# Two-layer dual-stream transformer block with latent, neighborhood and retention attention

A Trainium2 kernel in Tile, and a series of changes to it. Each change is traced through the code, then its result is given.

The kernel runs `DEPTH = 2` layers over 512 main tokens and 256 context tokens, each with three attention branches, a gated mix, a norm, a feed-forward part in eight steps `j`, and a second norm. Most matmul operands are split into a high and a low part, and `mm3` adds three products in PSUM; ScalarE and VectorE move results to SBUF, while GpSimd takes some SBUF elementwise work. Tiles come from tagged pools such as `dbl` (30 slots), `sgl` (13), `graw` (1) and the PSUM banks `pd` (3). Background work is written as Python generators: `Fill` and `Pending` decide where their instructions fall in program order, and the tile framework derives the semaphores from that order. A `layer_norm` generator advances one `yield` per `pend.step()`, and layer 0's main-token result passes to layer 1 through the DRAM tiles `xd`.

## The inputs

The reference program's inputs, by name, type and shape:

~~~text
x: float32 [1, 512, 1024]
c: float32 [1, 1024]
ctx: float32 [1, 256, 1024]
c_ctx: float32 [1024]
w_ada: float32 [2, 1024, 6144]
b_ada: float32 [2, 6144]
w_in: float32 [2, 1024, 7200]
ret_log_decay: float32 [2, 2, 4]
ret_gn_gain: float32 [2, 512]
na_rpb: float32 [2, 8, 15, 31]
mla_q_norm: float32 [2, 256]
mla_w_qup: float32 [2, 256, 768]
mla_kv_norm: float32 [2, 256]
mla_w_kvup: float32 [2, 256, 1024]
w_branch_ret: float32 [2, 512, 1024]
w_branch_na: float32 [2, 512, 1024]
w_branch_mla: float32 [2, 512, 1024]
w_out: float32 [2, 1024, 1024]
w_ff1: float32 [2, 1024, 4096]
w_ff2: float32 [2, 4096, 1024]
ln_gain: float32 [2, 2, 1024]
ln_bias: float32 [2, 2, 1024]
~~~

## The kernel

This version passes the check below. Parts that the changes do not touch are left out, as marked.

~~~python
import math
from contextlib import ExitStack
import concourse.bass as bass
import concourse.tile as tile
from concourse import mybir
from concourse._compat import with_exitstack
F32 = mybir.dt.float32
F32R = mybir.dt.float32r
BF16 = mybir.dt.bfloat16
AF = mybir.ActivationFunctionType
ALU = mybir.AluOpType
AX = mybir.AxisListType.X
PSUM = bass.MemoryType.PSUM
DEPTH = 2
D = 1024
KT = D // 128
NX = 512
NZ = 256
GW = 64
EPS = 1e-5
ALPHA = (2 * DEPTH) ** 0.25
NEG = -1.0e30
MLA_SCALE = 96.0 ** -0.5
N_DBL = 30
N_SGL = 13
N_PT = 2
N_FT = 3
N_IDLE = 16
N_PIN = 38
OPEN_SPARE = True
OPEN_W = 1024
OPEN_ACT = True
N_W = 3
W_DVE = 512
PACE = (0.12, 0.2, 0.3, 0.4, 1.0, 0.05)
WANT = ((4.0, 2.0, 6.0, 8.0), (4.0, 2.0, 6.0, 8.0))
RET_LAGS = ((0, 1, 3), (0, 1, 3))
class Units:
    def __init__(self):
        self.index = {}
        self.blocks = []
    def add(self, key, block):
        self.index[key] = len(self.blocks)
        self.blocks.append(block)
OFF = {}
# ... lines 46 to 67 left out
def pack_weights(inp):
    import numpy as np
    idx = unit_index()
    out = np.zeros((len(idx), 128, 1024), np.float32)
    def fm(w):
        k = w.shape[0] // 128
        return w.reshape(k, 128, w.shape[1]).transpose(1, 0, 2).reshape(128, -1)
    swap = np.concatenate([np.arange(16, 32), np.arange(16)])
    for l in range(DEPTH):
        wi, wa = inp["w_in"][l], inp["w_ada"][l]
        def put(key, block):
            out[idx[(l,) + key], :, : block.shape[1]] = block
        for c in range(48):
# ... lines 81 to 114 left out
SP_BADA, SP_GN, SP_QN, SP_KN, SP_LNG, SP_LNB, SP_LD = 0, 48, 52, 54, 56, 72, 88
SP_N = 96
# ... lines 117 to 119 left out
    def col(v):
        return v.reshape(-1, 128).T
# ... lines 122 to 130 left out
NA_START = (0, 8, 24, 32)
# ... lines 132 to 144 left out
TAB_N = 9
# ... lines 146 to 174 left out
class Fill:
    def __init__(self):
        self.urgent = []
        self.jobs = []
        self.credit = 0.0
        self.after = None
    def step(self):
        for queue in (self.urgent, self.jobs):
            while queue:
                c = next(queue[0], None)
                if c is not None:
                    if self.after:
                        self.after(c)
                    return c
                queue.pop(0)
        return None
    def feed(self, want):
        self.credit += want
        while self.credit > 0:
            c = self.step()
            if c is None:
                self.credit = 0.0
                return
            self.credit -= c
    def finish(self, gen):
        if gen in self.urgent:
            self.urgent.remove(gen)
        for _ in gen:
            pass
    def rest(self):
        while self.step() is not None:
            pass
class Pending:
    def __init__(self):
        self.queue = []
        self.late = []
    def add(self, gen):
        self.queue.append(gen)
    def step(self):
        for queue in (self.queue, self.late):
            while queue:
                if next(queue[0], "end") != "end":
                    return
                queue.pop(0)
    def urgent(self):
        while self.queue:
            self.step()
    def rest(self):
        while self.queue or self.late:
            self.step()
def cost(columns):
    return columns / 2400.0
@with_exitstack
def block_kernel(ctx, tc, xT, zT, cond, wu, sp, bias, tab, out):
    nc = tc.nc
    IDX = unit_index()
    const = ctx.enter_context(tc.tile_pool(name="const", bufs=1))
    dbls = ctx.enter_context(tc.tile_pool(name="dbls", bufs=N_DBL))
    sgls = ctx.enter_context(tc.tile_pool(name="sgls", bufs=N_SGL))
    pts_ = ctx.enter_context(tc.tile_pool(name="pts", bufs=N_PT))
    fts = ctx.enter_context(tc.tile_pool(name="fts", bufs=N_FT))
    wraw = ctx.enter_context(tc.tile_pool(name="wraw", bufs=3))
    graw = ctx.enter_context(tc.tile_pool(name="graw", bufs=1))
    wsp = ctx.enter_context(tc.tile_pool(name="wsp", bufs=N_W))
    small = ctx.enter_context(tc.tile_pool(name="small", bufs=4))
    dram = ctx.enter_context(tc.tile_pool(name="dram", bufs=1, space=bass.MemoryType.DRAM))
    ps_d = ctx.enter_context(tc.tile_pool(name="ps_d", bufs=3, space=PSUM))
    ps_s = ctx.enter_context(tc.tile_pool(name="ps_s", bufs=1, space=PSUM))
    ps_t = ctx.enter_context(tc.tile_pool(name="ps_t", bufs=1, space=PSUM))
    ps_o = ctx.enter_context(tc.tile_pool(name="ps_o", bufs=1, space=PSUM))
# ... lines 245 to 248 left out
    def dbl(s="d"):
        return dbls.tile([128, 1024], F32, tag="dbl", name=nm(s))
    def sgl(s="s"):
        return sgls.tile([128, 512], F32, tag="sgl", name=nm(s))
    def ft(s="f"):
        return fts.tile([128, 512], F32, tag="ft", name=nm(s))
    def bank_d():
        return ps_d.tile([128, 512], F32, tag="pd", name=nm("pd"))
    def bank_s():
        return ps_s.tile([128, 1024], F32, tag="pss", name=nm("pss"))
    def bank_t():
        return ps_t.tile([128, 1024], F32, tag="pst", name=nm("pst"))
    def bank_o():
        return ps_o.tile([128, 512], F32, tag="pso", name=nm("pso"))
    class Turns:
        def __init__(self, alloc):
            self.alloc, self.left = alloc, []
# ... lines 266 to 270 left out
    def tiny(n=4):
        return small.tile([128, 8], F32, tag="tiny", bufs=12, name=nm("tiny"))[:, :n]
    def R(ap):
        return ap.bitcast(F32R)
    act, dve, pool, pe, sync = nc.scalar, nc.vector, nc.gpsimd, nc.tensor, nc.sync
    fill, pend = Fill(), Pending()
    def hi_of(dst, src, scale=1.0):
        act.activation(R(dst), src, AF.Copy, scale=scale)
    def lo_of(dst, src, hi, eng=None):
        (eng or dve).tensor_tensor(R(dst), src, hi, op=ALU.subtract)
    pins = [N_PIN]
    def fetch_in(dst, src):
        i = sync.dma_start(dst, src)
        if pins[0] > 0:
            pins[0] -= 1
            tc.keep_in_program_order(i)
    spt = []
    for l in range(DEPTH):
        t = const.tile([128, SP_N], F32, name=f"sp{l}")
        sync.dma_start(t, sp[l])
        spt.append(t)
    ctab = const.tile([128, 136], F32, name="ctab")
    sync.dma_start(ctab, tab[7, :, :136])
    ident = ctab[:, :128]
    half = const.tile([128, 4], F32, name="half")
    dve.memset(half, -0.5)
    ones = const.tile([128, 1], F32, name="ones")
    dve.memset(ones, 1.0 / D)
    def load(*key, spare=False):
        raw = dbl("wraw") if spare else wraw.tile([128, 1024], F32, tag="wraw", name=nm("wraw"))
        fetch_in(raw, wu[IDX[key]])
        return raw
    def weight(*key, own=False, spare=False, w_dve=W_DVE):
        raw = load(*key, spare=spare)
        if own:
            w = (dbl("w"), dbl("w"))
        else:
            t = wsp.tile([128, 2, 1024], F32, tag="wsp", name=nm("wsp"))
            w = (t[:, 0], t[:, 1])
        hi_of(w[0], raw)
        for eng, cols in ((dve, slice(0, w_dve)), (pool, slice(w_dve, 1024))):
            if cols.start < cols.stop:
                lo_of(w[1][:, cols], raw[:, cols], w[0][:, cols], eng)
        return w
    def mm3(ps, a, b, start, stop):
        pe.matmul(ps, R(a[0]), R(b[0]), start=start, stop=False)
        pe.matmul(ps, R(a[0]), R(b[1]), start=False, stop=False)
        pe.matmul(ps, R(a[1]), R(b[0]), start=False, stop=stop)
    def cut(pair, cols):
        return (pair[0][:, cols], pair[1][:, cols])
    def fm(ps, w, off, h, ks, nk):
        for k in ks:
            o = off + 128 * k
            mm3(ps, cut(w, slice(o, o + 128)), h[k], k == 0, k == nk - 1)
    def fm_groups(w, off, groups, nk):
        r = []
        for h, n in groups:
            p = bank_d()[:, :n]
            fm(p, w, off, h, range(nk), nk)
            r.append(p)
        return r
    mods = [const.tile([128, 48, 2], F32, name=f"mod{l}") for l in range(DEPTH)]
    MOD_ADJUST = ((0, 1), (1, 1), (0, 0.5 / ALPHA), (0, 1), (1, 1), (0, 1.0 / ALPHA))
    def conditioning():
        ts = [pts_.tile([128, 1536], F32, tag="pt", name=nm("cond")) for _ in range(2)]
# ... lines 336 to 341 left out
        return [t[:, :D] for t in ts] + [ts[0][:, D:].bitcast(BF16)]
    def modulation(l, c, raw, cs, pinned=False, shared=()):
        for t in shared:
            h = dbl("prod")
# ... lines 346 to 356 left out
    class Paced:
        def __init__(self, gen):
            self.gen, self.credit = gen, 0.0
        def step(self, rate):
            self.credit += rate
            while self.credit >= 1.0:
                self.credit -= 1.0
                next(self.gen, None)
        def rest(self):
            for _ in self.gen:
                pass
    def modulations(units, cs):
        def fetch(u):
            t = graw.tile([128, 1024], F32, tag="graw", name=nm("graw"))
# ... lines 371 to 375 left out
        for i, u in enumerate(units):
# ... lines 377 to 379 left out
            yield
    def mod(l, kind, f, tok):
        return mods[l][:, 8 * kind + f, tok : tok + 1]
    def halves(t, n):
        return [t[:, i * n : (i + 1) * n] for i in range(t.shape[-1] // n)]
    def new_operand(n, nk):
        if n == 512:
            return [tuple(halves(dbl("op"), 512)) for _ in range(nk)]
        if nk == 1:
            return [tuple(halves(sgl("op"), 256))]
        r = []
        for _ in range(nk // 2):
            a = halves(dbl("op"), 256)
            r += [(a[0], a[1]), (a[2], a[3])]
        return r
    def new_tiles(n, nk):
        r = []
        while len(r) < nk:
            r += halves(dbl("t"), n)
        return r[:nk]
    def split_into(pair, src, eng=None):
        hi_of(pair[0], src)
        lo_of(pair[1], src, pair[0], eng)
    def affine_split(pair, src, scale, shift, eng, by_act=False):
        t = sgl("mh")[:, : src.shape[-1]]
        if by_act:
            act.activation(t, src, AF.Identity, scale=scale, bias=shift)
        else:
            dve.tensor_scalar(t, src, scale, shift, op0=ALU.mult, op1=ALU.add)
        act.activation(R(pair[0]), src, AF.Identity, scale=scale, bias=shift)
        lo_of(pair[1], t, pair[0], eng)
    def transposed(src, nkt, ps):
# ... lines 412 to 414 left out
        t = pts_.tile([128, 1536], F32, tag="pt", name=nm("pt"))[:, : 256 * nkt].rearrange("p (k q) -> p k q", q=256)
# ... lines 416 to 419 left out
        return [t[:, k] for k in range(nkt)]
    def soft(p, src, nmax, scale):
        s = tiny(2)
        act.activation(p, src, AF.Exp, bias=nmax, scale=scale, accum_out=s[:, 0:1])
# ... lines 424 to 434 left out
    def fold(y, t, odd):
# ... lines 436 to 439 left out
        pool.tensor_tensor(y[a : a + 64], t[a : a + 64], s[a : a + 64], op=ALU.add)
    def v_tile(dst, ps, hd):
        n = ps.shape[-1] // hd
        v = ps.rearrange("p (h d) -> p h d", d=hd)
        d = dst[:, : 2 * hd * n].rearrange("p (h t d) -> p h t d", h=n, t=2)
        hi_of(d[:, :, 0], v)
        lo_of(d[:, :, 1], v, d[:, :, 0])
    def token_major(ps, lhs, ws, nk_unit, nk):
        for k in range(nk):
            w = ws[k // nk_unit]
# ... lines 450 to 454 left out
    def tok_tiles(h, n):
        def one(i):
            return lambda k: cut(h[k], slice(128 * i, 128 * i + 128))
        return [one(i) for i in range(n // 128)]
    def plain_item(get, pst, finish):
        st = {}
        def s0():
            scores, st["v"] = get()
            sps = st["s"]()
            for i in range(2):
                scores(sps[:, 256 * i : 256 * i + 256], i)
            m = tiny(2)
            dve.tensor_reduce(m, sps.rearrange("p (i n) -> p i n", i=2), AX, ALU.max, negate=True)
            p = st["p"] = sgl("p")
            for i in range(2):
                soft(p[:, 256 * i : 256 * i + 256], sps[:, 256 * i : 256 * i + 256], m[:, i : i + 1], 1.0)
        def s1():
            st["pt"] = transposed(st["p"], 4, pst())
        def s2():
            o = bank_o()
            for i in range(2):
                weighted(o[:, 256 * i : 256 * i + 256], st["v"], st["pt"][2 * i : 2 * i + 2])
            t = sgl("tz")[:, :256]
            gather_o(t.rearrange("p (b q) -> p b q", q=128), o, 2)
            finish(t)
        return st, (s0, s1, s2)
    def pipeline(items, lags, want, tick=None):
        n = len(items)
        for t in range(n + lags[-1]):
# ... lines 484 to 487 left out
            if tick:
                tick(t)
    def token_sums(cols):
        ps = bank_o()
        for terms, c in cols:
# ... lines 493 to 498 left out
    class Normed:
        def __init__(self, l, gain, n, banks):
            self.g = [spt[l][:, gain + i : gain + i + 1] for i in range(2)]
            self.n = n
            self.raw = [sgl("pr")[:, :n] for _ in range(2)]
            self.sq = [sgl("sq")[:, :n] for _ in range(2)]
            for i in range(2):
                act.activation(self.raw[i], banks[i], AF.Copy)
                act.activation(self.sq[i], banks[i], AF.Square)
        def sums(self):
            nt = self.n // 128
            ss = token_sums([([q[:, 128 * i : 128 * i + 128] for q in self.sq], i) for i in range(nt)])
            self.rs = tiny(nt)
            dve.tensor_scalar(self.rs, ss[:, :nt], D / 256.0, EPS, op0=ALU.mult, op1=ALU.add)
            pool.tensor_tensor(self.rs, self.rs, half[:, 0:1].broadcast_to([128, nt]), op=ALU.pow)
        def result(self):
            ps = bank_d()[:, : self.n]
            spread(ps, 0, self.rs, self.n)
            o = new_operand(self.n, 2)
            for i in range(2):
                dve.scalar_tensor_tensor(self.raw[i], self.raw[i], self.g[i], ps, ALU.mult, ALU.mult)
                split_into(o[i], self.raw[i])
            return o
    def mla(l, hx, hz, need, qn, kn, kr, res, want, ahead):
        qtab, ktab = sgl("qtab"), sgl("ktab")
        sync.dma_start(qtab, tab[2])
        sync.dma_start(ktab, tab[3])
        ys = [[dram.tile([128, n], F32, name=f"my{l}_{i}_{n}") for i in range(4)] for n in ((NX, NZ) if need else (NX,))]
        res.extend(ys)
        krd = [dram.tile([32, 1024], F32, name=f"kr{l}_{i}") for i in range(2)]
        lhss = tok_tiles(kn[0], NX) + tok_tiles(kn[1], NZ)
        state = {}
        def prep_rope():
            krx, krz = new_operand(NX, 1)[0], new_operand(NZ, 1)[0]
            ps, pz = kr or fm_groups(weight(l, "pkr", 0), 0, [(hx, NX), (hz, NZ)], KT)
            t = sgl("kr")
            dve.tensor_tensor(t[64:128], ps[64:128], ktab[64:128], op=ALU.mult)
            t2 = sgl("kr2")
            act.activation(t2[64:96], t[96:128], AF.Copy)
            pool.tensor_tensor(t[64:96], t[64:96], t2[64:96], op=ALU.add)
            split_into([x[64:96] for x in krx], t[64:96])
            split_into([x[64:96] for x in krz], pz[64:96])
            for i in range(2):
                sync.dma_start(krd[0][:, 512 * i : 512 * i + 512], krx[i][64:96])
                for o in range(2):
                    sync.dma_start(krd[1][:, 512 * o + 256 * i : 512 * o + 256 * i + 256], krz[i][64:96])
        def fetch_values(hg):
            t = state["vw"] = sgl("vw")
            fetch_in(t, wu[IDX[l, "vup", hg]][:, :512])
        def prep_values(hg):
            vup = halves(dbl("vw"), 512)
            split_into(vup, state["vw"])
            vs = new_tiles(512, 6)
            for i0 in range(0, 6, 2):
                ps = bank_d()
                for i in range(2):
                    p = ps[:, 256 * i : 256 * i + 256]
                    token_major(p, lhss[i0 + i], [vup], 2, 2)
                    v_tile(vs[i0 + i], p, 64)
                yield cost(12 * 256)
            state["v", hg] = vs
        def fetch_pair(pair):
            t = state["w", pair] = graw.tile([128, 1024], F32, tag="graw", name=nm("wpair"))
            fetch_in(t[:, :512], wu[IDX[l, "qup", pair // 2]][:, 512 * (pair % 2) : 512 * (pair % 2) + 512])
            fetch_in(t[:, 512:768], wu[IDX[l, "kup", 0]][:, 256 * pair : 256 * pair + 256])
        def split_weight(raw):
            w = sgl("wp")
            w = (w[:, :256], w[:, 256:])
            split_into(w, raw)
            return w
        def prep_keys(pair):
            kup = split_weight(state["w", pair][:, 512:768])
            yield 0.0
            ts = [dbl("k") for _ in range(3)]
            for t, d in zip(ts, (krd[0], krd[0], krd[1])):
                sync.dma_start(t[64:96], d)
            kx2 = [tuple(halves(t, 512)) for t in ts[:2]]
            a = halves(ts[2], 256)
            kz2 = [(a[0], a[1]), (a[2], a[3])]
            for src, dst2 in zip(fm_groups(kup, 0, [(kn[0], NX), (kn[1], NZ)], 2), (kx2, kz2)):
                hi_of(dst2[0][0][0:64], src[0:64])
                lo_of(dst2[0][1][0:64], src[0:64], dst2[0][0][0:64])
                t = sgl("kt")[:, : src.shape[-1]]
                act.activation(t[0:64], src[64:128], AF.Copy)
                hi_of(dst2[1][0][0:64], t[0:64])
                lo_of(dst2[1][1][0:64], t[0:64], dst2[1][0][0:64])
            state["k", pair] = (kx2, kz2)
            yield cost(6 * 768)
        def prep_query(head):
            qup = split_weight(state["w", head // 2][:, 256 * (head % 2) : 256 * (head % 2) + 256])
            if head % 2 and head < 7:
                fetch_pair(head // 2 + 1)
            yield 0.0
            pq = fm_groups(qup, 0, [(qn[0], NX)] + ([(qn[1], NZ)] if need else []), 2)
            qx, qz = new_operand(NX, 1)[0], None
            t = sgl("q")
            dve.tensor_tensor(t, pq[0], qtab, op=ALU.mult)
            t2 = sgl("q2")
            act.activation(t2[64:96], t[96:128], AF.Copy)
            pool.tensor_tensor(t[64:96], t[64:96], t2[64:96], op=ALU.add)
            hi_of(qx[0][0:96], t[0:96])
            lo_of(qx[1][0:96], t[0:96], qx[0][0:96])
            if need:
                qz = new_operand(NZ, 1)[0]
                t = sgl("qz")[:, :NZ]
                act.activation(t[0:96], pq[1][0:96], AF.Copy, scale=MLA_SCALE)
                hi_of(qz[0][0:96], t[0:96])
                lo_of(qz[1][0:96], t[0:96], qz[0][0:96])
            state["q", head] = (qx, qz)
            yield cost(6 * (768 if need else 512))
# ... lines 609 to 624 left out
        def done(head, g, t):
            odd = head % 2
            if not odd:
                state["y", g] = sgl("my")[:, : t.shape[-1]]
            y = state["y", g]
            fold(y, t, odd)
            if odd:
                sync.dma_start(ys[g][head // 2], y)
# ... lines 633 to 649 left out
            def s1():
                st["pt"] = transposed(st["p"], 6, bank_t())
# ... lines 652 to 664 left out
        def z_item(head):
            def get():
                qz = state["q", head][1]
                kz = state["k", head // 2][1][head % 2]
                vh = [v[:, 128 * (head % 4) : 128 * (head % 4) + 128] for v in state["v", head // 4]]
                return (lambda ps, i: scores(ps, qz, kz, i)), vh[4:6]
            st, stages = plain_item(get, bank_t, lambda t: done(head, 1, t))
            st["s"] = lambda: bank_s()[:, :512]
            return stages
        fetch_values(0)
        fetch_pair(0)
        jobs[0] = [prep_keys(0), prep_query(0)]
        prep_rope()
        for g in jobs[0]:
            next(g)
        fill.feed(want)
        for _ in prep_values(0):
            pass
        fill.feed(want)
        for g in jobs[0]:
            fill.finish(g)
        fill.feed(want)
        items = []
        for head in range(8):
            items += [x_item(head, i) for i in range(4)] + ([z_item(head)] if need else [])
        def tick(t):
            if t == len(items) // 2 - 4:
                fetch_values(1)
            if t == len(items) // 2 + 1:
                for _ in prep_values(1):
                    pass
        pipeline(items, (0, 1, 2), want, tick)
    class Natten:
        def __init__(self, l, hx, hz, need, res):
            self.l, self.hx, self.hz, self.need = l, hx, hz, need
            self.ys = [[dram.tile([128, n], F32, name=f"ny{l}_{i}_{n}") for i in range(4)]
                       for n in ((NX, NZ) if need else (NX,))]
            res.extend(self.ys)
            self.state = {}
            self.jobs = {}
            self.bank = Turns(bank_s)
            self.bank_t = Turns(bank_t)
        def values(self, hg):
            l = self.l
            lhss = tok_tiles(self.hx, NX) + tok_tiles(self.hz, NZ)
            wv = [weight(l, "nv", hg, j) for j in range(2)]
            vd = dram.tile([NX, 512], F32, name=f"vd{l}_{hg}")
# ... lines 712 to 726 left out
            self.state["v", hg] = (vx, vz)
        def stacked(self, dst, src, scale, view, query):
            xs, low = dst
            for o, x in enumerate(xs):
# ... lines 731 to 734 left out
                if not query:
                    pool.tensor_copy(R(x[q]), x[r])
        def project(self, name, pair, scale, zneed):
            w = weight(self.l, name, pair)
            query = name == "nq"
# ... lines 740 to 754 left out
        def pair_jobs(self, pair):
            return [self.project("nk", pair, 1.0, True), self.project("nq", pair, 0.125, self.need)]
        def start(self):
            t = graw.tile([128, 1024], F32, tag="graw", name=nm("zbias"))
# ... lines 759 to 766 left out
        def load_bias(self, n):
            if n < 32:
                head, b = divmod(n, 4)
                i = sync.dma_start(self.zbias[n % 2][:, :256], bias[self.l, head, b // 2, :, 256 * (b % 2) : 256 * (b % 2) + 256])
                if n < 2:
                    tc.keep_in_program_order(i)
        def queue_next(self, pair, ahead):
            if pair == 3:
                ahead()
                return
            self.jobs[pair + 1] = self.pair_jobs(pair + 1) + ([self.values(1)] if pair == 1 else [])
            fill.urgent.extend(self.jobs[pair + 1])
        def x_item(self, pair, o, b, ahead):
            st = {}
            state = self.state
# ... lines 782 to 804 left out
            def s1():
                st["pt"] = transposed(st["p"], 4, self.bank_t())
# ... lines 807 to 828 left out
        def z_item(self, pair, o):
            state = self.state
            head = 2 * pair + o
            vc = slice(128 * (head % 4), 128 * (head % 4) + 128)
            def get():
                qz, kz, vz = state["nq", pair][1], state["nk", pair][1], state["v", pair // 2][1]
                def scores(ps, i):
                    self.scores(ps, qz, slice(128 * i, 128 * i + 128), kz, slice(0, 256), o)
                return scores, [vz[0][:, vc], vz[1][:, vc]]
            def finish(t):
                if o == 0:
                    state["yz"] = sgl("nyz")[:, :256]
                fold(state["yz"], t, o)
                if o:
                    sync.dma_start(self.ys[1][pair], state["yz"])
            st, stages = plain_item(get, self.bank_t, finish)
            st["s"] = self.bank
            return stages
        def run(self, want, ahead):
            items = []
            for head in range(8):
                items += [self.x_item(head // 2, head % 2, b, ahead) for b in range(4)]
                if self.need:
                    items.append(self.z_item(head // 2, head % 2))
            pipeline(items, (0, 2, 3), want)
    def ret_gates(l, hx, hz, need, store):
        tiles = (tok_tiles(hx, NX) + tok_tiles(hz, NZ))[: 6 if need else 4]
        for p2 in range(2):
            for i in range(len(tiles)):
                store[p2, i] = [dram.tile([128, 256], F32, name=f"gd{l}_{p2}_{i}_{dr}") for dr in range(2)]
        for p2 in range(2):
            for dr, name in enumerate(("gf", "gb")):
                wg = [weight(l, name, p2, j) for j in range(2)]
                for i, lhs in enumerate(tiles):
                    p = bank_d()[:, :256]
                    token_major(p, lhs, wg, 4, KT)
                    g = ft("gt")[:, :256]
                    act.activation(g, p, AF.Tanh, scale=0.5)
                    dve.scalar_tensor_tensor(g, g, 1.0, p, ALU.add, ALU.mult)
                    sync.dma_start(store[p2, i][dr], g)
                    yield cost(24 * 256)
    class Retention:
        def __init__(self, l, hx, hz, need, gates, res):
            self.l, self.hx, self.hz, self.need, self.gates = l, hx, hz, need, gates
            self.ys = [[dram.tile([128, n], F32, name=f"ry{l}_{i}_{n}") for i in range(2)] + [None, None]
                       for n in ((NX, NZ) if need else (NX,))]
            res.extend(self.ys)
            S = spt[l]
            e, u, d, r = tiny(8), tiny(8), tiny(8), tiny(8)
            lg = self.lg = const.tile([128, 8], F32, name=f"lg{l}")
            act.activation(e, S[:, SP_LD : SP_LD + 8], AF.Exp)
            dve.tensor_scalar(u, e, -1.0, 1.0, op0=ALU.mult, op1=ALU.add)
            dve.tensor_scalar(d, u, -1.0, 1.0, op0=ALU.mult, op1=ALU.add)
            act.activation(u, u, AF.Ln)
            dve.tensor_scalar(r, d, 1e-30, 0.0, op0=ALU.max, op1=ALU.add)
            dve.reciprocal(r, r)
            dve.tensor_tensor(r, r, e, op=ALU.mult)
            dve.tensor_tensor(u, u, r, op=ALU.mult)
            dve.tensor_scalar(d, d, 0.0, -1.0, op0=ALU.is_equal, op1=ALU.mult)
            dve.tensor_tensor(d, d, e, op=ALU.mult)
            dve.tensor_tensor(lg, u, d, op=ALU.add)
            kd = self.kd = const.tile([128, 2, 4, 2], F32, name=f"kd{l}")
            cd = self.cd = const.tile([128, 4], F32, name=f"cd{l}")
            for i in range(2):
                for dr in range(2):
                    dve.tensor_scalar(kd[:, i, :, dr], lg[:, 4 * dr : 4 * dr + 4], ctab[:, 130 + 2 * dr + i : 131 + 2 * dr + i], 0.0, op0=ALU.mult, op1=ALU.add)
            act.activation(kd, kd, AF.Exp)
            for dr in range(2):
                rows = slice(64 * dr, 64 * dr + 64)
                act.activation(cd[rows], lg[rows, 4 * dr : 4 * dr + 4], AF.Exp, scale=256.0)
            self.state = {}
            self.bank = Turns(bank_s)
        def prep(self, p2):
# ... lines 902 to 907 left out
            sync.dma_start(sin, tab[1])
            def rotated(name, scale, zneed):
                w = weight(l, name, p2)
                ps = fm_groups(w, 0, [(hx, NX)] + ([(hz, NZ)] if zneed else []), KT)
# ... lines 912 to 1014 left out
        def item(self, p2, o, c):
# ... lines 1016 to 1040 left out
            def s1():
# ... lines 1042 to 1064 left out
                mv = small.tile([128, 4, 2], F32, tag="mv", name=nm("mv"))
                st6 = small.tile([128, 4, 6], F32, tag="st6", name=nm("st6"))
                rs = small.tile([128, 4], F32, tag="rs", name=nm("rs"))
# ... lines 1068 to 1093 left out
            return s0, s1, s2
        def run(self, p2, want, later):
            items = [self.item(p2, o, c) for o in range(2) for c in range(3 if self.need else 2)]
            pipeline(items, RET_LAGS[p2], want, lambda t: later.step(PACE[1]))
    def gate_tiles(l, groups, store):
        for b in range(3):
            for f in range(KT):
                store[b, f] = [dram.tile([128, n], F32, name=f"gg{l}_{b}_{f}_{n}") for _, n in groups]
# ... lines 1102 to 1121 left out
    def branch(l, b, sizes, y, gates, total, final, ops=None):
# ... lines 1123 to 1133 left out
        for i, (f, g, n) in enumerate(tiles):
# ... lines 1135 to 1154 left out
            else:
                s = sgl("ms")[:, :n]
                dve.scalar_tensor_tensor(s, t, 1.0, ps, ALU.add, ALU.mult)
                (dve if final else pool).tensor_tensor(a, a, s, op=ALU.add)
                if final:
                    split_into(final[g][f], a, pool)
            yield cost(12 * n)
    class Stats:
        def __init__(self, n):
            self.n = n
            self.s, self.q = sgl("lns")[:, :n], sgl("lnq")[:, :n]
            self.first = None
        def add(self, f, u):
            if f == 0:
                act.activation(self.q, u, AF.Square)
                self.first = u
                return
            t = sgl("lnt")[:, : self.n]
            act.activation(t, u, AF.Square)
            dve.tensor_tensor(self.q, self.q, t, op=ALU.add)
            (pool if f % 2 and f < KT - 1 else dve).tensor_tensor(self.s, self.first if f == 1 else self.s, u, op=ALU.add)
    def layer_norm(l, which, tok, us, st, dst, lm, kind, ready):
        n, nt = st.n, st.n // 128
        yield
        ss = token_sums([([st.s[:, 128 * i : 128 * i + 128]], i) for i in range(nt)]
                        + [([st.q[:, 128 * i : 128 * i + 128]], nt + i) for i in range(nt)])
        m, v = tiny(nt), tiny(nt)
        dve.tensor_copy(m, ss[:, :nt])
        dve.tensor_tensor(v, m, m, op=ALU.mult)
        dve.tensor_tensor(v, ss[:, nt : 2 * nt], v, op=ALU.subtract)
        dve.tensor_scalar(v, v, 0.0, EPS / ALPHA ** 2, op0=ALU.max, op1=ALU.add)
        pool.tensor_tensor(v, v, half[:, 0:1].broadcast_to([128, nt]), op=ALU.pow)
        S = spt[l]
        c = 8 * which
        gain, shift = S[:, SP_LNG + c : SP_LNG + c + 8], S[:, SP_LNB + c : SP_LNB + c + 8]
        if dst is not None:
            sc = mods[lm][:, 8 * kind + 8 : 8 * kind + 16, tok]
            sh = mods[lm][:, 8 * kind : 8 * kind + 8, tok]
            gain2, shift2 = tiny(8), tiny(8)
            dve.tensor_tensor(gain2, gain, sc, op=ALU.mult)
            dve.tensor_tensor(shift2, shift, sc, op=ALU.mult)
            dve.tensor_tensor(shift2, shift2, sh, op=ALU.add)
        yield
        ps = bank_s()
        spread(ps, 0, m, n)
        spread(ps, 512, v, n)
        mean, rstd = ps[:, :n], st.s
        act.activation(rstd, ps[:, 512 : 512 + n], AF.Copy)
        for f in range(KT):
            u = us[f]
            dve.tensor_tensor(u, u, mean, op=ALU.subtract)
            dve.tensor_tensor(u, u, rstd, op=ALU.mult)
            if dst is not None:
                affine_split(dst[f], u, gain2[:, f : f + 1], shift2[:, f : f + 1], pool)
            if dst is None:
                act.activation(u, u, AF.Identity, scale=gain[:, f : f + 1], bias=shift[:, f : f + 1])
                ready(f)
            if f % 2:
                yield
        def finish():
            for f in range(KT):
                act.activation(us[f], us[f], AF.Identity, scale=gain[:, f : f + 1], bias=shift[:, f : f + 1])
                ready(f)
                yield
        if dst is not None and ready:
            pend.late.append(finish())
    NAMES = (("pkv", 0), ("pkv", 1), ("pq", 0), ("pq", 1))
    def first_weights(l, which, **kw):
        return [weight(l, *NAMES[i], own=i >= 2, **kw) for i in which]
    def outer(banks, ws, h, k):
        for ps, w in zip(banks, ws):
            fm(ps, w, 0, h, [k], KT)
    def normed_all(specs, want):
        ns = [Normed(*s) for s in specs]
        for x in ns:
            x.sums()
        fill.feed(want)
        r = []
        for x in ns:
            r.append(x.result())
        return r
    xd = [dram.tile([128, NX], F32, name=f"xd{f}") for f in range(KT)]
    def opening():
# ... lines 1238 to 1258 left out
        for k in range(KT):
# ... lines 1260 to 1265 left out
            if k > 0:
                outer(bx, ws, hx, k - 1)
                outer(bz, ws, hz, k - 1)
        outer(bx, ws, hx, KT - 1)
        outer(bz, ws, hz, KT - 1)
        return hx, hz, ws, bx, bz
    hx = hz = None
    start = None
    for l in range(DEPTH):
        need = l < DEPTH - 1
        want = WANT[l]
        if l == 0:
            hx, hz, ws, bx, bz = opening()
            groups = [(hx, NX), (hz, NZ)]
            kx_, kz_ = Normed(0, SP_KN, NX, bx[:2]), Normed(0, SP_KN, NZ, bz[:2])
            kx_.sums()
            kz_.sums()
            b3 = bs3 = bank_s()[:, :256]
            fm(b3, ws[3], 0, hz, range(KT), KT)
            kn, kr = [kx_.result(), kz_.result()], None
            qx_ = Normed(0, SP_QN, NX, bx[2:])
            qx_.sums()
            qz_ = Normed(0, SP_QN, NZ, [bz[2], b3])
            qz_.sums()
        else:
            groups = [(hx, NX)]
            kn, qx_, qz_, kr = start
        g_ret, g_mix = {}, {}
        y_ret, y_na, y_mla = [], [], []
        fill.jobs.append(ret_gates(l, hx, hz, need, g_ret))
        fill.jobs.append(gate_tiles(l, groups, g_mix))
        fill.feed(want[0])
        qn = [qx_.result()] + ([qz_.result()] if need else [])
        na = Natten(l, hx, hz, need, y_na)
        ret = Retention(l, hx, hz, need, g_ret, y_ret)
        mla(l, hx, hz, need, qn, kn, kr, y_mla, want[0], na.start)
        preps = [ret.prep(0), ret.prep(1)]
        na.run(want[1], lambda: fill.urgent.append(preps[0]))
        fill.finish(preps[0])
        fill.urgent.append(preps[1])
        later = Paced(iter(()))
        if l == 0:
            later = Paced(modulations([(0, c) for c in range(16, 48)] + [(1, c) for c in range(48)], conditioning()))
            fill.after = lambda c: later.step(c * PACE[0])
        ret.run(0, want[2], later)
        fill.finish(preps[1])
        fill.rest()
        sizes = [n for _, n in groups]
        total = []
        fill.jobs.append(branch(l, 2, sizes, y_mla, g_mix, total, None))
        fill.jobs.append(branch(l, 1, sizes, y_na, g_mix, total, None))
        ret.run(1, want[3], later)
        fill.rest()
        ops = branch_operands(sizes, y_ret, (2, 3))
# ... lines 1320 to 1336 left out
        def nothing(f):
            pass
        for r, (b, cols) in enumerate(rounds):
# ... lines 1340 to 1343 left out
            st = Stats(n)
            def finish(f, ps):
                dve.scalar_tensor_tensor(uu[f], ps, mod(l, 2, f, tok), uu[f], ALU.mult, ALU.add)
                st.add(f, uu[f])
# ... lines 1348 to 1366 left out
        for j in range(8):
            apart = j in (0, 7)
            for rnd in [[r] for r in rounds] if apart else [[(b, slice(0, n)) for b, (_, n) in enumerate(bufs)]]:
# ... lines 1370 to 1383 left out
                def evacuate(g, f, ps):
                    b, c = rnd[g]
                    tok = bufs[b][0]
                    a = acc[b][f][:, c]
                    if j == 0:
                        act.activation(a, ps, AF.Copy)
                    elif j < 7:
                        dve.tensor_tensor(a, ps, a, op=ALU.add)
                        if j == 6:
                            dve.scalar_tensor_tensor(a, a, mod(l, 5, f, tok), us[b][f][:, c], ALU.mult, ALU.add)
                    else:
                        dve.scalar_tensor_tensor(a, ps, mod(l, 5, f, tok), a, ALU.mult, ALU.add)
                        stats.add(f, a)
                for i in range(4):
                    w = weight(l, "ff2", j, i)
                    if i == 0:
                        bt = bank_t() if len(rnd) == 2 else None
                        banks = []
                        for jj in range(2):
                            for g, n in enumerate(ns):
                                ps = (bank_d() if g == len(ns) - 1 else bt[:, 512 * jj : 512 * jj + 512])[:, :n]
                                fm(ps, w, 512 * jj, hid[g], range(3), 4)
                                banks.append((g, jj, ps))
                        for g, jj, ps in banks:
                            fm(ps, w, 512 * jj, hid[g], [3], 4)
                            evacuate(g, jj, ps)
                    else:
                        for jj in range(2):
                            for g, n in enumerate(ns):
                                ps = bank_d()[:, :n]
                                fm(ps, w, 512 * jj, hid[g], range(4), 4)
                                evacuate(g, 2 * i + jj, ps)
                    later.step(PACE[4 if 1 <= j <= 6 else 3])
                    pend.step()
                if j == 5:
                    pend.rest()
                if j == 6:
                    later.rest()
                if last:
                    b, cols = rnd[0]
                    tok, n = bufs[b][0], ns[0]
                    aa = [a[:, cols] for a in acc[b]]
                    ready = None
                    if need:
                        h_next[tok] = new_operand(n, KT)
                    if tok == 0:
                        def ready(f, cols=cols, aa=aa):
                            sync.dma_start(xd[f] if need else out[128 * f : 128 * f + 128, cols], aa[f])
                    ln = layer_norm(l, 1, tok, aa, stats, h_next[tok] if need else None, l + 1, 0, ready)
                    pend.add(ln)
        if need:
            hx, hz = h_next
            pend.step()
            ws = first_weights(l + 1, range(4)) + [weight(l + 1, "pkr", 0, own=True)]
            bz = [bank_d()[:, :NZ] for _ in range(2)]
            fm(bz[0], ws[0], 0, hz, range(KT), KT)
            pend.step()
            fm(bz[1], ws[1], 0, hz, range(KT), KT)
            kz_ = Normed(l + 1, SP_KN, NZ, bz)
            pend.urgent()
            krz = bank_d()[:, :NZ]
            fm(krz, ws[4], 0, hz, range(KT), KT)
            t = sgl("krz")[:, :NZ]
            act.activation(t, krz, AF.Copy)
            kz_.sums()
            bt = bank_t()
            bx = [bank_d(), bank_d(), bt[:, :512], bt[:, 512:], bank_d()]
            for k in range(KT):
                outer(bx, ws, hx, k)
            kz_ = kz_.result()
            kx_ = Normed(l + 1, SP_KN, NX, bx[:2])
            kx_.sums()
            qx_ = Normed(l + 1, SP_QN, NX, bx[2:4])
            qx_.sums()
            start = ([kx_.result(), kz_], qx_, None, (bx[4], t))
            pend.rest()
        else:
            pend.rest()
def kernel(**inputs):
    import numpy as np
    import concourse.bacc as bacc
    from concourse.bass_utils import run_bass_kernel_spmd
    inp = {k: np.ascontiguousarray(v) for k, v in inputs.items()}
    arrays = {
        "xT": np.ascontiguousarray(inp["x"][0].T),
        "zT": np.ascontiguousarray(inp["ctx"][0].T),
        "cond": np.stack([inp["c"][0], inp["c_ctx"]]),
        "wu": pack_weights(inp),
        "sp": pack_small(inp),
        "bias": pack_bias(inp["na_rpb"]),
        "tab": tables(),
    }
    nc = bacc.Bacc("TRN2", target_bir_lowering=False, num_devices=1)
    aps = {k: nc.dram_tensor(k, v.shape, mybir.dt.from_np(v.dtype), kind="ExternalInput").ap() for k, v in arrays.items()}
    o = nc.dram_tensor("outT", (D, NX), F32, kind="ExternalOutput").ap()
    with tile.TileContext(nc) as tc:
        block_kernel(tc, aps["xT"], aps["zT"], aps["cond"], aps["wu"], aps["sp"], aps["bias"], aps["tab"], o)
    r = run_bass_kernel_spmd(nc, [arrays], core_ids=[0])
    return np.ascontiguousarray(r.results[0]["outT"].T)[None]
~~~

## The check

Each version is built for the chip and then run in the instruction-level simulator with its race detector on. The run must end, and the outputs must be finite and agree with the reference within bounds. A version can fail by a data race (a PSUM bank conflict among them), a semaphore race, a deadlock, NaN or inf, wrong values, a read of memory that it has not written, or a refusal by the build. The simulator fills memory that was never written with NaN and refuses most reads of bytes that still belong to an earlier tile. Tile gives a tile its slot at its first write; tiles of one tag take their slots in the order in which the code first writes them, while other ready work may be reordered; a deadlock over slots is found when the kernel is built.

## Change 1, to the kernel above

~~~diff
--- before.py
+++ after.py
@@ -312,6 +312,14 @@
             if cols.start < cols.stop:
                 lo_of(w[1][:, cols], raw[:, cols], w[0][:, cols], eng)
         return w
+    def weight_part(key, off, n):
+        raw = sgl("wpr")[:, :n]
+        fetch_in(raw, wu[IDX[key]][:, off : off + n])
+        w = (dbl if n > 256 else sgl)("wp").rearrange("p (t n) -> p t n", t=2)
+        w = (w[:, 0, :n], w[:, 1, :n])
+        hi_of(w[0], raw)
+        lo_of(w[1], raw, w[0])
+        return w
     def mm3(ps, a, b, start, stop):
         pe.matmul(ps, R(a[0]), R(b[0]), start=start, stop=False)
         pe.matmul(ps, R(a[0]), R(b[1]), start=False, stop=False)
@@ -519,7 +527,7 @@
                 dve.scalar_tensor_tensor(self.raw[i], self.raw[i], self.g[i], ps, ALU.mult, ALU.mult)
                 split_into(o[i], self.raw[i])
             return o
-    def mla(l, hx, hz, need, qn, kn, kr, res, want, ahead):
+    def mla(l, hx, hz, need, qn, kn, res, want, ahead):
         qtab, ktab = sgl("qtab"), sgl("ktab")
         sync.dma_start(qtab, tab[2])
         sync.dma_start(ktab, tab[3])
@@ -530,24 +538,23 @@
         state = {}
         def prep_rope():
             krx, krz = new_operand(NX, 1)[0], new_operand(NZ, 1)[0]
-            ps, pz = kr or fm_groups(weight(l, "pkr", 0), 0, [(hx, NX), (hz, NZ)], KT)
+            w = weight(l, "pkr", 0)
+            ps, pz = fm_groups(w, 0, [(hx, NX), (hz, NZ)], KT)
             t = sgl("kr")
             dve.tensor_tensor(t[64:128], ps[64:128], ktab[64:128], op=ALU.mult)
             t2 = sgl("kr2")
             act.activation(t2[64:96], t[96:128], AF.Copy)
             pool.tensor_tensor(t[64:96], t[64:96], t2[64:96], op=ALU.add)
-            split_into([x[64:96] for x in krx], t[64:96])
-            split_into([x[64:96] for x in krz], pz[64:96])
+            hi_of(krx[0][64:96], t[64:96])
+            lo_of(krx[1][64:96], t[64:96], krx[0][64:96])
+            hi_of(krz[0][64:96], pz[64:96])
+            lo_of(krz[1][64:96], pz[64:96], krz[0][64:96])
             for i in range(2):
                 sync.dma_start(krd[0][:, 512 * i : 512 * i + 512], krx[i][64:96])
                 for o in range(2):
                     sync.dma_start(krd[1][:, 512 * o + 256 * i : 512 * o + 256 * i + 256], krz[i][64:96])
-        def fetch_values(hg):
-            t = state["vw"] = sgl("vw")
-            fetch_in(t, wu[IDX[l, "vup", hg]][:, :512])
         def prep_values(hg):
-            vup = halves(dbl("vw"), 512)
-            split_into(vup, state["vw"])
+            vup = weight_part((l, "vup", hg), 0, 512)
             vs = new_tiles(512, 6)
             for i0 in range(0, 6, 2):
                 ps = bank_d()
@@ -671,25 +678,21 @@
             st, stages = plain_item(get, bank_t, lambda t: done(head, 1, t))
             st["s"] = lambda: bank_s()[:, :512]
             return stages
-        fetch_values(0)
         fetch_pair(0)
-        jobs[0] = [prep_keys(0), prep_query(0)]
         prep_rope()
-        for g in jobs[0]:
-            next(g)
         fill.feed(want)
         for _ in prep_values(0):
             pass
         fill.feed(want)
-        for g in jobs[0]:
-            fill.finish(g)
+        jobs[0] = [prep_keys(0), prep_query(0)]
+        begin_jobs = jobs[0]
+        fill.finish(begin_jobs[0])
+        fill.finish(begin_jobs[1])
         fill.feed(want)
         items = []
         for head in range(8):
             items += [x_item(head, i) for i in range(4)] + ([z_item(head)] if need else [])
         def tick(t):
-            if t == len(items) // 2 - 4:
-                fetch_values(1)
             if t == len(items) // 2 + 1:
                 for _ in prep_values(1):
                     pass
@@ -1172,7 +1175,7 @@
             t = sgl("lnt")[:, : self.n]
             act.activation(t, u, AF.Square)
             dve.tensor_tensor(self.q, self.q, t, op=ALU.add)
-            (pool if f % 2 and f < KT - 1 else dve).tensor_tensor(self.s, self.first if f == 1 else self.s, u, op=ALU.add)
+            (pool if f % 2 else dve).tensor_tensor(self.s, self.first if f == 1 else self.s, u, op=ALU.add)
     def layer_norm(l, which, tok, us, st, dst, lm, kind, ready):
         n, nt = st.n, st.n // 128
         yield
@@ -1282,14 +1285,14 @@
             kz_.sums()
             b3 = bs3 = bank_s()[:, :256]
             fm(b3, ws[3], 0, hz, range(KT), KT)
-            kn, kr = [kx_.result(), kz_.result()], None
+            kn = [kx_.result(), kz_.result()]
             qx_ = Normed(0, SP_QN, NX, bx[2:])
             qx_.sums()
             qz_ = Normed(0, SP_QN, NZ, [bz[2], b3])
             qz_.sums()
         else:
             groups = [(hx, NX)]
-            kn, qx_, qz_, kr = start
+            kn, qx_, qz_ = start
         g_ret, g_mix = {}, {}
         y_ret, y_na, y_mla = [], [], []
         fill.jobs.append(ret_gates(l, hx, hz, need, g_ret))
@@ -1298,7 +1301,7 @@
         qn = [qx_.result()] + ([qz_.result()] if need else [])
         na = Natten(l, hx, hz, need, y_na)
         ret = Retention(l, hx, hz, need, g_ret, y_ret)
-        mla(l, hx, hz, need, qn, kn, kr, y_mla, want[0], na.start)
+        mla(l, hx, hz, need, qn, kn, y_mla, want[0], na.start)
         preps = [ret.prep(0), ret.prep(1)]
         na.run(want[1], lambda: fill.urgent.append(preps[0]))
         fill.finish(preps[0])
@@ -1434,28 +1437,24 @@
         if need:
             hx, hz = h_next
             pend.step()
-            ws = first_weights(l + 1, range(4)) + [weight(l + 1, "pkr", 0, own=True)]
+            ws = first_weights(l + 1, range(4))
             bz = [bank_d()[:, :NZ] for _ in range(2)]
             fm(bz[0], ws[0], 0, hz, range(KT), KT)
             pend.step()
             fm(bz[1], ws[1], 0, hz, range(KT), KT)
             kz_ = Normed(l + 1, SP_KN, NZ, bz)
             pend.urgent()
-            krz = bank_d()[:, :NZ]
-            fm(krz, ws[4], 0, hz, range(KT), KT)
-            t = sgl("krz")[:, :NZ]
-            act.activation(t, krz, AF.Copy)
             kz_.sums()
             bt = bank_t()
-            bx = [bank_d(), bank_d(), bt[:, :512], bt[:, 512:], bank_d()]
+            bx = [bank_d(), bank_d(), bt[:, :512], bt[:, 512:]]
             for k in range(KT):
                 outer(bx, ws, hx, k)
             kz_ = kz_.result()
             kx_ = Normed(l + 1, SP_KN, NX, bx[:2])
             kx_.sums()
-            qx_ = Normed(l + 1, SP_QN, NX, bx[2:4])
+            qx_ = Normed(l + 1, SP_QN, NX, bx[2:])
             qx_.sums()
-            start = ([kx_.result(), kz_], qx_, None, (bx[4], t))
+            start = ([kx_.result(), kz_], qx_, None)
             pend.rest()
         else:
             pend.rest()
~~~

The change has `prep_rope` project `pkr` itself in both layers, loads `vup` through a new `weight_part`, starts `jobs[0]` after `prep_values(0)`, and gives every odd `Stats` sum to `pool`. Two things are to be checked: whether `hx`, `hz` and the `pd` banks serve `prep_rope` in the second layer, and whether the `sgl` slots of `wpr` and the `graw` tile of `fetch_pair(0)` are released without a deadlock.

At the end of layer 0 `hx, hz = h_next` binds both operands, and `pend.urgent()` drains the queued norms before layer 1. `Natten.values` reads both again through `tok_tiles`, and a tile is released only after its last reader, so `fm_groups(w, 0, [(hx, NX), (hz, NZ)], KT)` finds them intact. That call takes two of three `pd` slots. `ps` is read by `dve.tensor_tensor` and `pz` by `hi_of` and `lo_of`, all inside `prep_rope`, ahead of any later `bank_d()` in `fill.feed(want)` or `prep_values`. `start` and its unpacking both hold three entries.

`wpr` is written by one DMA and read by the `hi_of` and `lo_of` just below; it uses one `sgl` slot, as `vw` did, for a shorter span. The `graw` tile has three `split_weight` readers: `prep_keys(0)` and `prep_query(0)`, run by `fill.finish`, and `prep_query(1)`, which splits before its `fetch_pair(1)`. Neither release waits on code that comes after the next use of the slot.

For f = 7, `Stats.add` gives `pool` SBUF tiles, as it does for f = 1, 3 and 5, so GpSimd meets no PSUM operand.

Verdict: it passes the check.

Result: the version passed the check.

## Change 2, on top of change 1

This one passes the check and is taken as given; some later changes start from it.

~~~diff
--- before.py
+++ after.py
@@ -1418,8 +1418,6 @@
                                 evacuate(g, 2 * i + jj, ps)
                     later.step(PACE[4 if 1 <= j <= 6 else 3])
                     pend.step()
-                if j == 5:
-                    pend.rest()
                 if j == 6:
                     later.rest()
                 if last:
~~~

## Change 3, on top of change 2

~~~diff
--- before.py
+++ after.py
@@ -207,20 +207,15 @@
 class Pending:
     def __init__(self):
         self.queue = []
-        self.late = []
     def add(self, gen):
         self.queue.append(gen)
     def step(self):
-        for queue in (self.queue, self.late):
-            while queue:
-                if next(queue[0], "end") != "end":
-                    return
-                queue.pop(0)
-    def urgent(self):
         while self.queue:
-            self.step()
+            if next(self.queue[0], "end") != "end":
+                return
+            self.queue.pop(0)
     def rest(self):
-        while self.queue or self.late:
+        while self.queue:
             self.step()
 def cost(columns):
     return columns / 2400.0
@@ -553,8 +548,12 @@
                 sync.dma_start(krd[0][:, 512 * i : 512 * i + 512], krx[i][64:96])
                 for o in range(2):
                     sync.dma_start(krd[1][:, 512 * o + 256 * i : 512 * o + 256 * i + 256], krz[i][64:96])
+        def fetch_values(hg):
+            t = state["vw"] = sgl("vw")
+            fetch_in(t, wu[IDX[l, "vup", hg]][:, :512])
         def prep_values(hg):
-            vup = weight_part((l, "vup", hg), 0, 512)
+            vup = halves(dbl("vw"), 512)
+            split_into(vup, state["vw"])
             vs = new_tiles(512, 6)
             for i0 in range(0, 6, 2):
                 ps = bank_d()
@@ -678,8 +677,12 @@
             st, stages = plain_item(get, bank_t, lambda t: done(head, 1, t))
             st["s"] = lambda: bank_s()[:, :512]
             return stages
+        fetch_values(0)
         fetch_pair(0)
+        jobs[0] = [prep_keys(0), prep_query(0)]
         prep_rope()
+        for g in jobs[0]:
+            next(g)
         fill.feed(want)
         for _ in prep_values(0):
             pass
@@ -1209,18 +1212,10 @@
             dve.tensor_tensor(u, u, rstd, op=ALU.mult)
             if dst is not None:
                 affine_split(dst[f], u, gain2[:, f : f + 1], shift2[:, f : f + 1], pool)
-            if dst is None:
-                act.activation(u, u, AF.Identity, scale=gain[:, f : f + 1], bias=shift[:, f : f + 1])
-                ready(f)
+            act.activation(u, u, AF.Identity, scale=gain[:, f : f + 1], bias=shift[:, f : f + 1])
+            ready(f)
             if f % 2:
                 yield
-        def finish():
-            for f in range(KT):
-                act.activation(us[f], us[f], AF.Identity, scale=gain[:, f : f + 1], bias=shift[:, f : f + 1])
-                ready(f)
-                yield
-        if dst is not None and ready:
-            pend.late.append(finish())
     NAMES = (("pkv", 0), ("pkv", 1), ("pq", 0), ("pq", 1))
     def first_weights(l, which, **kw):
         return [weight(l, *NAMES[i], own=i >= 2, **kw) for i in which]
@@ -1424,12 +1419,14 @@
                     b, cols = rnd[0]
                     tok, n = bufs[b][0], ns[0]
                     aa = [a[:, cols] for a in acc[b]]
-                    ready = None
                     if need:
                         h_next[tok] = new_operand(n, KT)
-                    if tok == 0:
+                        def ready(f, tok=tok, aa=aa):
+                            if tok == 0:
+                                sync.dma_start(xd[f], aa[f])
+                    else:
                         def ready(f, cols=cols, aa=aa):
-                            sync.dma_start(xd[f] if need else out[128 * f : 128 * f + 128, cols], aa[f])
+                            sync.dma_start(out[128 * f : 128 * f + 128, cols], aa[f])
                     ln = layer_norm(l, 1, tok, aa, stats, h_next[tok] if need else None, l + 1, 0, ready)
                     pend.add(ln)
         if need:
@@ -1441,7 +1438,7 @@
             pend.step()
             fm(bz[1], ws[1], 0, hz, range(KT), KT)
             kz_ = Normed(l + 1, SP_KN, NZ, bz)
-            pend.urgent()
+            pend.rest()
             kz_.sums()
             bt = bank_t()
             bx = [bank_d(), bank_d(), bt[:, :512], bt[:, 512:]]
@@ -1453,7 +1450,6 @@
             qx_ = Normed(l + 1, SP_QN, NX, bx[2:])
             qx_.sums()
             start = ([kx_.result(), kz_], qx_, None)
-            pend.rest()
         else:
             pend.rest()
 def kernel(**inputs):
~~~

The change applies gain and shift inside the main `layer_norm` loop, drops `late` and `urgent`, restores `fetch_values` with a call for group 0, and creates a first `jobs[0]` pair before `prep_rope`, advanced by one `next(g)` each after it. Two things are to be checked: whether `state["vw"]` holds the `vup` weights of group `hg` at each `prep_values(hg)` call, and whether `affine_split` reads `u` before the in-place activation overwrites it.

`state` is created once per `mla` call, and `state["vw"]` is set inside `fetch_values`, a name absent from the version it starts from, so no unchanged line calls it. The diff adds one call, `fetch_values(0)`, which loads `wu[IDX[l, "vup", 0]][:, :512]`. `prep_values(0)` splits that tile. Later `tick` reaches `t == len(items) // 2 + 1`, t = 21 in layer 0 with 40 items, and runs `prep_values(1)`. Its `split_into(vup, state["vw"])` reads the same tile, kept alive by this reader, so no unwritten byte is touched. `state["v", 1]` is thus built from group 0's weights, and `z_item` picks it by `state["v", head // 4]` for heads 4 to 7. Those heads weight the wrong value vectors, and the finite error reaches the output.

In `affine_split`, `dve.tensor_scalar` and `act.activation` both read `u` before `act.activation(u, u, ...)` is issued, and the framework keeps this write after those reads; that place holds. The first `jobs[0]` pair is replaced after one yield, which only leaves two split weights unread.

Verdict: it gives wrong values.

Result: the version gave wrong values.

~~~text
output 0 (1, 512, 1024): relative error 1.354e+00 (under 2e-2 is asked for); farthest at (0, 171, 420): 10.296208381652832 for -4.192772388458252
~~~

## Change 4, on top of change 1

~~~diff
--- before.py
+++ after.py
@@ -1219,8 +1219,6 @@
                 act.activation(us[f], us[f], AF.Identity, scale=gain[:, f : f + 1], bias=shift[:, f : f + 1])
                 ready(f)
                 yield
-        if dst is not None and ready:
-            pend.late.append(finish())
     NAMES = (("pkv", 0), ("pkv", 1), ("pq", 0), ("pq", 1))
     def first_weights(l, which, **kw):
         return [weight(l, *NAMES[i], own=i >= 2, **kw) for i in which]
~~~

The change removes the two lines that append `finish()` to `pend.late` at the end of `layer_norm`. Two things are to be checked: whether `us[f]` still receives its gain and shift before the `j == 6` residual reads it, and whether `ready` still stores every `xd[f]` before the next layer reads it.

For a norm with `dst`, the main loop subtracts the mean, multiplies by `rstd` and calls `affine_split`. The activation that puts `gain` and `shift` into `u` stands in the branch `if dst is None:` and in the nested `finish()`. `finish` is local to `layer_norm`, and the removed `pend.late.append(finish())` was its only call. So `us[f]` stays normalized but unscaled when the residual at `j == 6` adds it. This is a finite value error that stops nothing by itself.

At `j == 7` in layer 0 the norm of `tok == 0` receives `h_next[tok]` as `dst`, which skips the other `ready(f)` call. The store `sync.dma_start(xd[f] if need else ...)` sits inside that `ready`, so none of the eight stores is issued. The `xd` tiles, [128, 512] in DRAM, keep their fill, which is NaN in the simulator. Layer 1 takes its main-token residual from them, and every element is affected. Whatever these bytes held, it would not be layer 0's result, so the output would be wrong with any other fill too.

Verdict: it produces NaN or inf.

Result: the version produced NaN or inf.

~~~text
NonfiniteError: xd0_108 has 65536 nan elements, 100%
~~~

## Change 5, on top of change 2

~~~diff
--- before.py
+++ after.py
@@ -207,20 +207,15 @@
 class Pending:
     def __init__(self):
         self.queue = []
-        self.late = []
     def add(self, gen):
         self.queue.append(gen)
     def step(self):
-        for queue in (self.queue, self.late):
-            while queue:
-                if next(queue[0], "end") != "end":
-                    return
-                queue.pop(0)
-    def urgent(self):
         while self.queue:
-            self.step()
+            if next(self.queue[0], "end") != "end":
+                return
+            self.queue.pop(0)
     def rest(self):
-        while self.queue or self.late:
+        while self.queue:
             self.step()
 def cost(columns):
     return columns / 2400.0
@@ -1209,18 +1204,10 @@
             dve.tensor_tensor(u, u, rstd, op=ALU.mult)
             if dst is not None:
                 affine_split(dst[f], u, gain2[:, f : f + 1], shift2[:, f : f + 1], pool)
-            if dst is None:
-                act.activation(u, u, AF.Identity, scale=gain[:, f : f + 1], bias=shift[:, f : f + 1])
-                ready(f)
+            act.activation(u, u, AF.Identity, scale=gain[:, f : f + 1], bias=shift[:, f : f + 1])
+            ready(f)
             if f % 2:
                 yield
-        def finish():
-            for f in range(KT):
-                act.activation(us[f], us[f], AF.Identity, scale=gain[:, f : f + 1], bias=shift[:, f : f + 1])
-                ready(f)
-                yield
-        if dst is not None and ready:
-            pend.late.append(finish())
     NAMES = (("pkv", 0), ("pkv", 1), ("pq", 0), ("pq", 1))
     def first_weights(l, which, **kw):
         return [weight(l, *NAMES[i], own=i >= 2, **kw) for i in which]
@@ -1424,12 +1411,14 @@
                     b, cols = rnd[0]
                     tok, n = bufs[b][0], ns[0]
                     aa = [a[:, cols] for a in acc[b]]
-                    ready = None
                     if need:
                         h_next[tok] = new_operand(n, KT)
-                    if tok == 0:
+                        def ready(f, tok=tok, aa=aa):
+                            if tok == 0:
+                                sync.dma_start(xd[f], aa[f])
+                    else:
                         def ready(f, cols=cols, aa=aa):
-                            sync.dma_start(xd[f] if need else out[128 * f : 128 * f + 128, cols], aa[f])
+                            sync.dma_start(out[128 * f : 128 * f + 128, cols], aa[f])
                     ln = layer_norm(l, 1, tok, aa, stats, h_next[tok] if need else None, l + 1, 0, ready)
                     pend.add(ln)
         if need:
@@ -1441,7 +1430,7 @@
             pend.step()
             fm(bz[1], ws[1], 0, hz, range(KT), KT)
             kz_ = Normed(l + 1, SP_KN, NZ, bz)
-            pend.urgent()
+            pend.rest()
             kz_.sums()
             bt = bank_t()
             bx = [bank_d(), bank_d(), bt[:, :512], bt[:, 512:]]
@@ -1453,7 +1442,6 @@
             qx_ = Normed(l + 1, SP_QN, NX, bx[2:])
             qx_.sums()
             start = ([kx_.result(), kz_], qx_, None)
-            pend.rest()
         else:
             pend.rest()
 def kernel(**inputs):
~~~

The change applies gain and shift and calls `ready` inside the main `layer_norm` loop for every call, removes `late` and `urgent`, and defines `ready` for both token groups. Two things are to be checked: whether both reads of `u` in `affine_split` precede the in-place activation that overwrites it, and whether `ready` is callable in every `layer_norm` call and stores each `xd[f]` and `out` block.

`affine_split` issues two readers of `src`: `dve.tensor_scalar(t, src, ...)` and `act.activation(R(pair[0]), src, ...)`; its `lo_of` works from `t`. The in-place `act.activation(u, u, ...)` comes after both in program order, and the framework holds that write until both reads are done. The six yields stand where they stood, after the same `dst[f]` writes, so each `pend.step()` issues as much of `dst` as in the version it starts from. `us[f]` is rescaled along with `dst[f]`, ahead of `j == 6`. `pend.rest()` empties `queue` before `outer(bx, ws, hx, k)`.

At `j == 7` both branches of `if need:` define `ready`. In layer 0 it stores `xd[f]` for `tok == 0` and does nothing for the context; in layer 1 it stores `out[128 * f : 128 * f + 128, cols]`. Default arguments bind each round's `aa`, `tok` or `cols`, and f runs over all eight blocks. For the norm before the feed-forward, `finish()` already called `ready(f)`, with the printed no-op `nothing` at that site, so that argument is callable.

Verdict: it passes the check.

Result: the version passed the check.
